# A change to a kernel

A Trainium2 kernel in raw Bass. Each change is traced through the code before it is run; then its result is given, and at the end why.

## The inputs

From the reference program:

~~~python
D_MODEL = 1024
BATCH = 1
SEQ = 256
DEPTH = 2
CHUNK = 64
RMS_EPS = 1e-6
CONV_WIDTH = D_MODEL // 2
SHORT_CONV_K = 3
SB_HEADS = 8
SB_HEAD_DIM = 64
SB_WIDTH = SB_HEADS * SB_HEAD_DIM
Q_BLOCK = 128
EVEN_PROJ = 3 * CONV_WIDTH + 3 * SB_WIDTH
EVEN_MIX = CONV_WIDTH + SB_WIDTH
D_INNER = 2 * D_MODEL
SSM_HEAD_DIM = 64
SSM_HEADS = D_INNER // SSM_HEAD_DIM
SSM_GROUPS = 8
SSM_HPG = SSM_HEADS // SSM_GROUPS
SSM_STATE = 128
SSM_CONV_K = 4
SSM_CONV_DIM = D_INNER + 2 * SSM_GROUPS * SSM_STATE
ODD_PROJ = D_INNER + SSM_CONV_DIM + SSM_HEADS
N_EXPERT_GROUPS = 4
EXPERTS_PER_GROUP = 8
N_EXPERTS = N_EXPERT_GROUPS * EXPERTS_PER_GROUP
TOP_K_EXPERT = 2
EXPERT_FF = 512
MOE_BLOCK = 256
kernel_name = 'hybrid_conv_stickbreak_ssd_hmoe'
~~~

The reference program's inputs, by name, type and shape:

~~~text
x: float32 [1, 256, 1024]
even_w_in: float32 [1, 1024, 3072]
even_conv_w: float32 [1, 3, 512]
even_w_out: float32 [1, 1024, 1024]
odd_in_proj: float32 [1, 1024, 6176]
odd_conv_w: float32 [1, 4, 4096]
odd_conv_b: float32 [1, 4096]
odd_dt_bias: float32 [1, 32]
odd_a_log: float32 [1, 32]
odd_d_skip: float32 [1, 32]
odd_norm_w: float32 [1, 2048]
odd_out_proj: float32 [1, 2048, 1024]
norm_mix: float32 [2, 1024]
norm_ffn: float32 [2, 1024]
router_g_w: float32 [2, 1024, 4]
router_g_b: float32 [2, 4]
router_e_w: float32 [2, 4, 1024, 8]
router_e_b: float32 [2, 4, 8]
expert_w_gate: float32 [2, 32, 1024, 512]
expert_w_up: float32 [2, 32, 1024, 512]
expert_w_down: float32 [2, 32, 512, 1024]
final_norm: float32 [1024]
~~~

## The kernel

This version passes the check below. Parts that the changes do not touch are left out, as marked.

~~~python
from contextlib import ExitStack
import concourse.bass as bass
from concourse import mybir
F32 = mybir.dt.float32
BF16 = mybir.dt.bfloat16
I32 = mybir.dt.int32
ALU = mybir.AluOpType
ACT = mybir.ActivationFunctionType
AX = mybir.AxisListType.X
P = 128
D = 1024
KC = D // P
TT = 2
SEQ = TT * P
EVEN_UNITS = 4
ODD_UNITS = 8
HPG = 4
HD = 64
# ... lines 19 to 24 left out
FF = 512
# ... lines 26 to 31 left out
NORMS = 5
MAXB = SEQ // CAP
EPS = 1e-6
# ... lines 35 to 43 left out
    def link(self, ins):
        ins.then_inc(self.sem, 1)
        self.n += 1
        self.eng.wait_ge(self.sem, self.base + self.n)
SEMS = """
x_in0 x_in1 par_vec par_conv par_head par_row par_wr fnorm_in out_stored
consts_pool
c0_in c1_in c2_in wo_in
# ... lines 52 to 59 stand in the diff
cs_copied cs_out csr_in seg_done decay_done cb_done xst_done xdt_done y_done yz_done yss_done yms_done yguess mix1_done
logits route_d route_e mask_done ranks table_done pos_t pg_done
# ... lines 62 to 64 left out
def trunk_program(nc, x, even_w_in, even_conv_w, even_w_out, odd_in_proj, odd_conv_w, odd_conv_b,
# ... lines 66 to 68 left out
    with ExitStack() as ctx:
# ... lines 70 to 73 left out
        S = {n: ctx.enter_context(nc.semaphore(n)) for n in SEMS}
        h = sb("h", [P, TT, D])
        hs = sb("hs", [P, TT, KC, P])
        hnT = sb("hnT", [P, KC, SEQ])
        w_gu = [sb(f"w_gu{s}", [P, 2, KC, FF]) for s in range(2)]
        w_dn = [sb(f"w_dn{s}", [P, FF // P, D]) for s in range(2)]
# ... lines 80 to 85 stand in the diff
        lower = sb("lower", [P, P])
        strict = sb("strict", [P, P])
        ones = sb("ones", [P, P])
# ... lines 89 to 93 left out
        minus_half = sb("minus_half", [P, TT])
        turned = sb("turned", [NE, NE // QUAD, 2 * QUAD - 1])
        nmix = sb("nmix", [P, 2, KC])
        nffn = sb("nffn", [P, 2, KC])
        conv_raw = sb("conv_raw", [P, P])
        vec_raw = sb("vec_raw", [60, P])
        conv_cols = sb("conv_cols_sb", [P, P])
        vec_cols = sb("vec_cols", [P, 60])
# ... lines 102 to 108 left out
        st = sb("st", [P, 6, TT])
# ... lines 110 to 117 left out
            def take(*shape, rows=P):
                n = 1
                for k in shape:
                    n *= k
                v = arena[0:rows, at[0]:at[0] + n]
                at[0] += n
                assert at[0] <= limit, at[0]
                if len(shape) == 2:
                    v = v.rearrange("p (a b) -> p a b", a=shape[0])
                if len(shape) == 3:
                    v = v.rearrange("p (a b c) -> p a b c", a=shape[0], b=shape[1])
                return v
            return take
# ... lines 131 to 141 stand in the diff
        sz = [take(2, SEQ) for _ in range(2)]
        xT = [take(2, SEQ) for _ in range(2)]
        bcT = [take(2, SEQ) for _ in range(2)]
# ... lines 145 to 154 left out
        take = carve(XDN)
# ... lines 156 to 175 left out
        ov_cum, ov_ids, ov_base = take(NE), take(OV_LIST), take(OV_LIST)
# ... lines 177 to 184 stand in the diff
        sums = st[:, 0:4, :].rearrange("p a t -> p (a t)").rearrange("p (t a) -> p t a", t=TT)
        fnorm = hnT[:, 0:4, :].rearrange("p a b -> p (a b)")
        y_out = w_c[0][:, :, :, :].rearrange("p k a b -> p (k a b)").rearrange("p (t d) -> p t d", t=TT)
        acc = ps("acc", [P, 4, 512])
        pa, pb, wa, wb = (ps(n, [P, 512]) for n in ("pa", "pb", "wa", "wb"))
        BANKS = [pa, pb, wa, wb]
        pa2, pb2 = (b[:, :].rearrange("p (a b) -> p a b", a=2) for b in (pa, pb))
# ... lines 192 to 194 left out
        o_XG = pb[:, 0:256].rearrange("p (k s) -> p k s", k=KC)
        Y_ps = wb[:, 256:512]
        GU = [b[:, 0:256].rearrange("p (g n) -> p g n", g=2) for b in (wa, pa)]
# ... lines 198 to 204 stand in the diff
        cs_d = nc.dram_tensor("cs_rows", (HEADS, SEQ), F32, kind="Internal").ap()
# ... lines 206 to 222 stand in the diff
                if c < 2:
                    first = u * 256 + (0, XB0)[c]
                    sp_.dma_start(w_c[c][:, :, :, :].rearrange("p k a b -> p k (a b)"),
                                  w_in_o[:, :, first:first + 256]).then_inc((S["c0_in"], S["c1_in"])[c], 16)
                else:
# ... lines 228 to 234 stand in the diff
                    sp_.wait_ge(S["decay_done"], g)
                sp_.dma_start(csr, cs_d[HPG * g:HPG * g + HPG, :].partition_broadcast(P)).then_inc(S["csr_in"], 16)
            def expert_part(l, e, part, after=None):
                s = SLOT[e]
                if after is not None:
                    sp_.wait_ge(S["dn_done" if part == 2 else "gu_done"], after + 1)
                w = (expert_w_gate, expert_w_up, expert_w_down)[part][l, ds(e, 1), :, :]
                if part < 2:
                    sp_.dma_start(w_gu[s][:, part], w.rearrange("a (p k) f -> p (a k) f", k=KC)
                                  ).then_inc((S["gu_in0"], S["gu_in1"], S["gu_in2"])[s], 16)
                else:
                    sp_.dma_start(w_dn[s][:, :, :], w.rearrange("a (j p) n -> p (a j) n", p=P)
                                  ).then_inc((S["dn_in0"], S["dn_in1"], S["dn_in2"])[s], 16)
# ... lines 248 to 264 left out
            def expert_stream(l):
                for e in range(3, NE):
# ... lines 267 to 271 left out
                    for part in range(3):
# ... lines 273 to 295 stand in the diff
            for c in (2, 1, 0):
# ... lines 297 to 303 left out
            for g in range(ODD_UNITS - 1):
# ... lines 305 to 310 left out
                if g + 2 < ODD_UNITS:
                    expert_part(1, (1, 1, 1, 0, 0, 0)[g], g % 3, (NE - 2, NE - 2, NE - 2, NE - 1, NE - 1, NE - 1)[g])
            rows_odd(ODD_UNITS - 1)
            sp_.wait_ge(S["z1_done"], ODD_UNITS)
# ... lines 315 to 321 stand in the diff
            for t in range(TT):
# ... lines 323 to 326 left out
        def _(pool):
            chain = Chain(pool, S["pool_chain"])
# ... lines 329 to 344 left out
            nc.gpsimd.affine_select(out=lower[:, :], in_=ones[:, :], compare_op=ALU.is_ge, fill=0.0,
# ... lines 346 to 353 stand in the diff
            chain = Chain(act, S["act_chain"])
            def af(*a, **k):
                return nc.scalar.activation(*a, **k)
            act.preload_act_table_set("natural_log_exp_and_others")
            act.dma_start(nmix[:, :, :], norm_mix.rearrange("l (p k) -> p l k", k=KC)).then_inc(S["par_vec"], 16)
            act.dma_start(conv_raw[:, :], odd_conv_w[0].rearrange("k (t c) -> (k t) c", c=P)).then_inc(S["par_conv"], 16)
            act.dma_start(vec_raw[0:32, :], odd_conv_b[0].rearrange("(t c) -> t c", c=P)).then_inc(S["par_conv"], 16)
            act.dma_start(vec_raw[32:48, :], odd_norm_w[0].rearrange("(t c) -> t c", c=P)).then_inc(S["par_conv"], 16)
            act.dma_start(vec_raw[48:60, :], even_conv_w[0].rearrange("k (t c) -> (k t) c", c=P)).then_inc(S["par_conv"], 16)
            def late_params():
                act.dma_start(nffn[:, :, :], norm_ffn.rearrange("l (p k) -> p l k", k=KC)).then_inc(S["par_wr"], 16)
                for l in range(2):
                    act.dma_start(wr[:, l, :, 0:NG],
                                  router_g_w[l].rearrange("(p k) g -> p k g", k=KC)).then_inc(S["par_wr"], 16)
                    for g in range(NG):
                        act.dma_start(wr[:, l, :, NG + EPG * g:NG + EPG * g + EPG],
                                      router_e_w[l, g].rearrange("(p k) e -> p k e", k=KC)).then_inc(S["par_wr"], 16)
# ... lines 371 to 375 left out
                act.dma_start(wdt[:, :, :], w_in_o[:, :, DT0:DT0 + HEADS]).then_inc(S["par_head"], 16)
# ... lines 377 to 447 stand in the diff
                if j == 0:
# ... lines 449 to 453 left out
            def overflow(k):
                act.wait_ge(S["ov_gu"], k + 1)
                af(o_eg, GU[0][:, 0, :], ACT.Exp, scale=-1.0).then_inc(S["ov_exp"], 1)
                act.wait_ge(S["ov_ht"], k + 1)
                af(o_hT, HT_ps, ACT.Copy).then_inc(S["ov_htc"], 1)
                act.wait_ge(S["ov_dn"], k + 1)
                af(o_y, Y_ps, ACT.Copy).then_inc(S["ov_yc"], 1)
            def moe(l):
# ... lines 462 to 467 left out
                af(ee[:, :, 0:5], dd[:, :, 0:5], ACT.Exp).then_inc(S["route_e"], 1)
                act.wait_ge(S["pos_t"], l + 1)
                af(PG, wa[0:NE, :], ACT.Copy).then_inc(S["pg_done"], 1)
# ... lines 471 to 538 left out
            af(w0, dtw, ACT.Exp).then_inc(S["alog_exp"], 1)
# ... lines 540 to 543 left out
            for g in range(ODD_UNITS):
                more = g + 1 < ODD_UNITS
# ... lines 546 to 556 left out
        def _(dve):
            chain = Chain(dve, S["dve_chain"])
            v = nc.vector
            link = chain.link
            def newton(r, x, tmp):
                link(v.tensor_tensor(tmp, r, r, ALU.mult))
# ... lines 563 to 586 stand in the diff
            for m in range(2 * QUAD - 1):
                v.tensor_copy(turned[:, :, m:m + 1], ident[0:NE, (QUAD - 1 - m) % QUAD:NE:QUAD].unsqueeze(2))
            v.memset(ch[:, 0:2], 0.0)
# ... lines 590 to 649 stand in the diff
                    return a.unsqueeze(2).to_broadcast([P, TT, n])
# ... lines 651 to 657 left out
            def route(l):
# ... lines 659 to 673 left out
                v.tensor_tensor(dd[:, :, 4:5], m2.unsqueeze(2), m1.unsqueeze(2), ALU.subtract).then_inc(S["route_d"], 1)
# ... lines 675 to 835 left out
            def odd_unit(g, p, more):
# ... lines 837 to 879 left out
                v.tensor_scalar(ms, wb[:, 0:SEQ], 1.0 / 256, EPS, ALU.mult, ALU.add).then_inc(S["yms_done"], 1)
                if more:
                    odd_x_silu(g + 1, 1 - p)
                    odd_bc_taps(g + 1)
# ... lines 884 to 890 stand in the diff
                                                 rg, ALU.mult, ALU.mult)
# ... lines 892 to 904 left out
        def _(pe):
            mm = nc.tensor.matmul
            def zero_acc():
                for b in range(4):
                    ins = mm(acc[:, b, :], zero_bf[:, 0:P], zero_bf[:, :], start=True, stop=True,
# ... lines 910 to 917 stand in the diff
                            o = BANKS[b][:, 256 * j + P * t:256 * j + P * t + P]
                            ins = nc.tensor.transpose(o, hs[:, t, 2 * b + j, :], ident[:, :])
                    ins.then_inc(S["hs_t"], 1)
# ... lines 921 to 929 stand in the diff
                return ins
            def project(dst, w, j, used=None):
                for k in range(KC):
                    ins = mm(dst, w[:, k, j, :], hnT[:, k, :], start=(k == 0), stop=(k == KC - 1))
                return ins
            def out_project(m, u):
                pe.wait_ge(S["wo_in"], (u + 1) * 16)
                for t in range(TT):
                    for n in range(4):
                        for j in range(2):
                            ins = mm(acc[:, 2 * t + n // 2, 256 * (n % 2):256 * (n % 2) + 256], m[:, j, P * t:P * t + P],
# ... lines 941 to 1021 stand in the diff
                    pe.wait_ge(S["par_wr"], 15 * 16)
                pe.wait_ge(S["h_part"], 4 * (2 * l + 1))
                by_tile(2 * l + 1, [acc[:, t, 0:NG + NE] for t in range(TT)], wr[:, l]).then_inc(S["logits"], 1)
# ... lines 1025 to 1029 left out
                mm(pb[:, 2 * NE:3 * NE], ones[:, :], mask[:, 1, :], start=False, stop=True).then_inc(S["ranks"], 1)
# ... lines 1031 to 1036 left out
            def rows_of(e, l):
# ... lines 1038 to 1040 left out
                mm(B_ps[:, :], sel, PG, start=True, stop=True).then_inc(S["b_done"], 1)
# ... lines 1042 to 1103 left out
            def moe(l):
# ... lines 1105 to 1108 left out
                for e in range(NE):
# ... lines 1110 to 1125 left out
                    nc.tensor.transpose(HT_ps, hb, ident[:, :]).then_inc(S["ht_done"], 1)
# ... lines 1127 to 1138 left out
                down_of(l, NE - 1)
# ... lines 1140 to 1159 stand in the diff
            def odd_c(g):
                project(pa[:, SEQ:], w_c[2], 1).then_inc(S["bc_done"], 1)
            transposes(2)
            pe.wait_ge(S["par_head"], 4 * 16)
            pe.wait_ge(S["h_part"], 8)
            by_tile(2, [acc[:, t, 0:HEADS] for t in range(TT)], wdt).then_inc(S["dt_raw"], 1)
# ... lines 1166 to 1171 left out
            mm(wb[:, 64:96], ones[:, :], dta[:, 0, :], start=True, stop=True).then_inc(S["cum_done"], 1)
# ... lines 1173 to 1176 left out
            def odd_scores(g, p):
# ... lines 1178 to 1186 left out
                mm(wa[:, SEQ:384], bt[:, P:], ct[:, P:], start=True, stop=True).then_inc(S["cb_done"], 1)
# ... lines 1188 to 1201 left out
            def odd_ss(g):
                pe.wait_ge(S["yz_done"], g + 1)
                for j in range(2):
                    ins = mm(wb[:, 0:SEQ], ones[:, :], sq[:, j, :], start=(j == 0), stop=(j == 1))
# ... lines 1206 to 1212 stand in the diff
                    odd_c0(g + 1)
# ... lines 1214 to 1246 left out
~~~

## The check

Each version is built for the chip and then run in the instruction-level simulator with its race detector on. The run must end, and the outputs must be finite and agree with the reference within bounds. A version can fail by a data race, a semaphore race, a deadlock, NaN or inf, wrong values, a read of memory that it has not written, or a refusal by the build. The simulator fills memory that was never written with NaN and refuses most reads of bytes that still belong to an earlier tile.

## Change 1, to the kernel above

~~~diff
--- before.py
+++ after.py
@@ -52,8 +52,10 @@
 gu_in0 gu_in1 gu_in2 dn_in0 dn_in1 dn_in2
 dve_chain act_chain pool_chain ovf_chain
 conv_raw_t conv_cols
+x_sq x_ms x_rstd x_hs x_t x_hnt_dve x_hnt_act
+wv_in0 wv_in1 wqk_in0 wqk_in1 wch_in wgb_in we_in
+v_done v_copied qk_done qk_copied gch_done hid_copied ch_done conv_done gb_done gb_used eo
 sum_sq mean_sq rstd hs_dve hs_act hs_t hnt_dve hnt_act h_part oproj_t0 y_ready
-gc_hid hid_copied ch_done gb_q gb_copied q_copied k_v kv_copied conv_done
 z_done z_copied z_log sp_done r_done att_in att_exp att_done av_done av_copied oproj
 dt_raw dt_pre dt_exp dt_ln dt_a cum_done cum_used dtw_done alog_exp
 z1_done z1_exp z1_silu x1_done x1_tap x1_conv x1_exp x1_silu bc_done bc_tap bc_conv bc_exp bc_silu
@@ -80,6 +82,11 @@
         w_x = sb("w_x", [P, 4, 2 * D])
         w_c = [w_x[:, j, :].rearrange("p (k a b) -> p k a b", k=KC, a=2) for j in range(3)]
         w_o = w_x[:, 3, :].rearrange("p (j n) -> p j n", j=2)
+        we_o = w_x[:, :, :].rearrange("p a (b n) -> p (a b) n", n=D)
+        we_qk, we_ch = (w_gu[i][:, :, :, :].rearrange("p a b f -> p (a b f)").rearrange(
+            "p (k a f) -> p k a f", k=KC, a=2) for i in range(2))
+        we_v, we_gb = (w_dn[i][:, :, :].rearrange("p j n -> p (j n)").rearrange("p (k f) -> p k f", k=KC)
+                       for i in range(2))
         w_gu.append(w_x[:, :, :].rearrange("p (g a) (k f) -> p g (a k) f", g=2, k=KC // 2))
         ident = sb("ident", [P, P])
         upper = sb("upper", [P, P])
@@ -131,11 +138,11 @@
         take = carve(XDN)
         qS = [take(SEQ) for _ in range(2)]
         kS = [take(SEQ) for _ in range(2)]
-        vS = [take(TT, P) for _ in range(2)]
-        hidS, gbS, ch = take(SEQ), take(SEQ), take(SEQ + 2)
-        cacc = take(SEQ)
-        zS, lS, sp, att = take(2, 384), take(2, 384), take(2, 384), take(2, 384)
-        mix = [take(2, SEQ) for _ in range(2)]
+        vA = take(TT, 4 * P)
+        hidS, ch = take(SEQ), take(SEQ + 2)
+        zS, lS, sp = take(2, 384), take(2, 384), take(2, 384)
+        att = lS
+        mixA = take(2 * EVEN_UNITS, SEQ)
         take = carve(ARENA)
         mix1 = [take(2, SEQ) for _ in range(2)]
         ez = take(2, SEQ)
@@ -177,8 +184,6 @@
         ov_pairs = hnT[:, 4:8, :].rearrange("p a b -> p (a b)").rearrange("p (i e) -> p i e", e=NE)
         squares = hs[:, :, :, :].rearrange("p t k m -> p t (k m)")
         def norm_parts(n):
-            if n == 0:
-                return [(t, slice(0, D)) for t in range(TT)]
             if n % 2:
                 return [(t, slice(512 * c, 512 * c + 512)) for t in range(TT) for c in range(2)]
             return [(t, slice(256 * c, 256 * c + 256)) for c in range(4) for t in range(TT)]
@@ -198,7 +203,7 @@
         HT_ps = wb[:, 0:P]
         w_in_e = even_w_in[0].rearrange("(p k) (b m) -> p k b m", k=KC, b=6)
         w_in_o = odd_in_proj[0].rearrange("(p k) n -> p k n", k=KC)
-        w_out_e = even_w_out[0].rearrange("(a c) n -> c a n", a=2)
+        w_out_e = even_w_out[0].rearrange("(j c) n -> c j n", c=P)
         w_out_o = odd_out_proj[0].rearrange("(a c) n -> c a n", c=P)
         h_d = x[0].rearrange("(t p) d -> p t d", p=P)
         out_d = out[0].rearrange("(t p) d -> p t d", p=P)
@@ -206,17 +211,6 @@
         block = ctx.enter_context(nc.Block())
         @block.sync
         def _(sp_):
-            def chunk_even(u, c):
-                blocks = (slice(1, 3), slice(0, 4, 3), slice(4, 6))[c]
-                if u:
-                    sp_.wait_ge((S["gc_hid"], S["gb_q"], S["k_v"])[c], u)
-                sp_.dma_start(w_c[c][:, :, :, :], w_in_e[:, :, blocks, P * u:P * u + P]
-                              ).then_inc((S["c0_in"], S["c1_in"], S["c2_in"])[c], 16)
-            def rows_even(u):
-                if u:
-                    sp_.wait_ge(S["oproj"], u)
-                a = w_out_e[P * u:P * u + P]
-                sp_.dma_start(w_o[:, :, :], a).then_inc(S["wo_in"], 16)
             def chunk_odd(u, c):
                 if u:
                     sp_.wait_ge((S["z1_done"], S["x1_done"], S["bc_done"])[c], u)
@@ -228,7 +222,8 @@
                     bc = w_in_o[:, :, BB0:DT0].rearrange("p k (a n) -> p k a n", a=2)
                     sp_.dma_start(w_c[2][:, :, :, :], bc[:, :, :, u * P:u * P + P]).then_inc(S["c2_in"], 16)
             def rows_odd(g):
-                sp_.wait_ge(S["oproj"], g + EVEN_UNITS)
+                if g:
+                    sp_.wait_ge(S["oproj"], g)
                 sp_.dma_start(w_o[:, :, :], w_out_o[:, 2 * g:2 * g + 2, :]).then_inc(S["wo_in"], 16)
             def decay_rows(g):
                 if g:
@@ -273,23 +268,26 @@
                         expert_part(l, e, part, NE * l + previous(e))
             for t in range(TT):
                 sp_.dma_start(h[:, t, :], h_d[:, t, :]).then_inc((S["x_in0"], S["x_in1"])[t], 16)
-            for c in range(3):
-                chunk_even(0, c)
-            rows_even(0)
-            for c in range(3):
-                chunk_even(1, c)
-            for u in range(2, EVEN_UNITS):
-                for c in range(3):
-                    expert_part(0, u - 2, c)
-                    chunk_even(u, c)
-                rows_even(u - 1)
-            rows_even(EVEN_UNITS - 1)
+            for i in range(2):
+                c = slice(256 * i, 256 * i + 256)
+                sp_.dma_start(we_v[:, :, c], w_in_e[:, :, 5, c]).then_inc(S[("wv_in0", "wv_in1")[i]], 16)
+                sp_.dma_start(we_qk[:, :, :, c], w_in_e[:, :, 3:5, c]).then_inc(S[("wqk_in0", "wqk_in1")[i]], 16)
+            sp_.dma_start(we_ch, w_in_e[:, :, 1:3, :]).then_inc(S["wch_in"], 16)
+            sp_.dma_start(we_gb, w_in_e[:, :, 0, :]).then_inc(S["wgb_in"], 16)
+            sp_.dma_start(we_o, w_out_e).then_inc(S["we_in"], 16)
             expert_part(0, 2, 2)
-            sp_.wait_ge(S["gc_hid"], EVEN_UNITS)
-            sp_.wait_ge(S["gb_q"], EVEN_UNITS)
+            sp_.wait_ge(S["v_done"], 2)
+            expert_part(0, 0, 2)
+            sp_.wait_ge(S["qk_done"], EVEN_UNITS)
+            expert_part(0, 0, 0)
+            expert_part(0, 0, 1)
+            sp_.wait_ge(S["gch_done"], EVEN_UNITS)
+            expert_part(0, 1, 0)
+            expert_part(0, 1, 1)
+            sp_.wait_ge(S["gb_done"], 2)
+            expert_part(0, 1, 2)
+            sp_.wait_ge(S["eo"], 4)
             expert_part(0, 2, 0)
-            sp_.wait_ge(S["k_v"], EVEN_UNITS)
-            sp_.wait_ge(S["oproj"], EVEN_UNITS)
             expert_part(0, 2, 1)
             expert_stream(0)
             sp_.wait_ge(S["gu_done"], OV_AT + 1)
@@ -315,7 +313,7 @@
             sp_.wait_ge(S["x1_done"], ODD_UNITS)
             expert_part(1, 2, 0)
             sp_.wait_ge(S["bc_done"], ODD_UNITS)
-            sp_.wait_ge(S["oproj"], EVEN_UNITS + ODD_UNITS)
+            sp_.wait_ge(S["oproj"], ODD_UNITS)
             expert_part(1, 2, 1)
             expert_part(1, 2, 2)
             expert_stream(1)
@@ -346,8 +344,12 @@
                                     base=0, pattern=[[-1, P]], channel_multiplier=1)
             nc.gpsimd.affine_select(out=strict[:, :], in_=ones[:, :], compare_op=ALU.is_gt, fill=0.0,
                                     base=0, pattern=[[1, P]], channel_multiplier=-1).then_inc(S["consts_pool"], 1)
-            for n in range(NORMS):
-                pool.wait_ge(S["mean_sq"], n + 1)
+            for t in range(TT):
+                pool.wait_ge(S["x_ms"], t + 1)
+                nc.gpsimd.tensor_tensor(st[:, 4, t:t + 1], st[:, 5, t:t + 1], minus_half[:, t:t + 1], ALU.pow
+                                        ).then_inc(S["x_rstd"], 1)
+            for n in range(1, NORMS):
+                pool.wait_ge(S["mean_sq"], n)
                 nc.gpsimd.tensor_tensor(st[:, 4, :], st[:, 5, :], minus_half[:, :], ALU.pow).then_inc(S["rstd"], 1)
         @block.scalar
         def _(act):
@@ -377,71 +379,86 @@
                 act.dma_start(skip_row[:, :], odd_d_skip[0].partition_broadcast(P)).then_inc(S["par_head"], 16)
             def norm(n, wcol):
                 for i, (t, cols) in enumerate(norm_parts(n)):
-                    if n == 0:
-                        act.wait_ge((S["x_in0"], S["x_in1"])[t], 16)
-                    else:
-                        act.wait_ge(S["h_part"], 4 * n - 3 + (i if n % 2 else i // TT))
+                    act.wait_ge(S["h_part"], 4 * n - 3 + (i if n % 2 else i // TT))
                     c = cols.start // (cols.stop - cols.start)
                     ins = af(squares[:, t, cols], h[:, t, cols], ACT.Square, accum_out=sums[:, t, c:c + 1])
                 ins.then_inc(S["sum_sq"], 1)
                 if wcol is None:
                     return
-                act.wait_ge(S["rstd"], n + 1)
+                act.wait_ge(S["rstd"], n)
                 af(hs[:, 1, :, :], h[:, 1, :].rearrange("p (q k) -> p k q", k=KC), ACT.Identity,
                    scale=st[:, 4, 1:2]).then_inc(S["hs_act"], 1)
                 for b in (2, 3):
-                    act.wait_ge(S["hs_t"], 4 * n + b + 1)
+                    act.wait_ge(S["hs_t"], 4 * n + b - 3)
                     for j in range(2):
                         k = 2 * b + j
                         af(hnT[:, k, :], BANKS[b][:, 256 * j:256 * j + 256], ACT.Identity,
                            scale=wcol[:, k:k + 1]).then_inc(S["hnt_act"], 1)
-            def even_c0(u):
-                act.wait_ge(S["gc_hid"], u + 1)
+            def even_norm():
+                for t in range(TT):
+                    act.wait_ge((S["x_in0"], S["x_in1"])[t], 16)
+                    af(squares[:, t, :], h[:, t, :], ACT.Square, accum_out=sums[:, t, 0:1]).then_inc(S["x_sq"], 1)
+                act.wait_ge(S["par_vec"], 16)
+                for t, b in ((0, pb), (1, wb)):
+                    act.wait_ge(S["x_t"], 2 * t + 2)
+                    for j in range(4):
+                        ins = af(hnT[:, 4 + j, P * t:P * t + P], b[:, P * j:P * j + P], ACT.Identity,
+                                 scale=nmix[:, 0, 4 + j:5 + j])
+                    ins.then_inc(S["x_hnt_act"], 1)
+            def even_v(i, bank):
+                act.wait_ge(S["v_done"], i + 1)
+                af(vA[:, :, 256 * i:256 * i + 256], bank, ACT.Copy).then_inc(S["v_copied"], 1)
+            def even_qk(u, bank):
+                act.wait_ge(S["qk_done"], u + 1)
+                af(qS[u % 2], bank[:, 0, :], ACT.Copy, scale=HD ** -0.5)
+                af(kS[u % 2], bank[:, 1, :], ACT.Copy).then_inc(S["qk_copied"], 1)
+            def even_hid(u, bank):
+                act.wait_ge(S["gch_done"], u + 1)
                 if u:
                     act.wait_ge(S["ch_done"], u)
-                af(hidS, pa[:, SEQ:2 * SEQ], ACT.Copy).then_inc(S["hid_copied"], 1)
-            def even_c1(u):
-                act.wait_ge(S["gb_q"], u + 1)
-                if u:
-                    act.wait_ge(S["conv_done"], u)
-                af(gbS, pb[:, 0:SEQ], ACT.Copy).then_inc(S["gb_copied"], 1)
-                af(qS[u % 2], pb[:, SEQ:2 * SEQ], ACT.Copy, scale=HD ** -0.5).then_inc(S["q_copied"], 1)
-            def even_c2(u):
-                act.wait_ge(S["k_v"], u + 1)
-                af(kS[u % 2], pa[:, 0:SEQ], ACT.Copy).then_inc(S["kv_copied"], 1)
-                af(vS[u % 2], pa2[:, 1, :].rearrange("p (t d) -> p t d", t=TT), ACT.Copy).then_inc(S["kv_copied"], 1)
+                af(hidS, bank[:, 1, :], ACT.Copy).then_inc(S["hid_copied"], 1)
             def even_attention_scores(u):
+                act.wait_ge(S["z_done"], u + 1)
                 for hh, w in enumerate((wa, wb)):
-                    act.wait_ge(S["z_done"], 2 * u + hh + 1)
-                    ins = af(zS[:, hh, :], w[:, 0:384], ACT.Copy)
-                    ins.then_inc(S["z_copied"], 1)
-                act.wait_ge(S["z_copied"], 2 * u + 2)
-                chain.link(af(lS, zS, ACT.Abs))
+                    ins = af(lS[:, hh, :], w[:, 0:384], ACT.Abs)
+                chain.link(ins)
                 chain.link(af(lS, lS, ACT.Exp, scale=-1.0))
                 af(lS, lS, ACT.Ln, bias=one_c[:, :]).then_inc(S["z_log"], 1)
+                if u:
+                    act.wait_ge(S["att_in"], u)
+                for hh, w in enumerate((wa, wb)):
+                    ins = af(zS[:, hh, :], w[:, 0:384], ACT.Copy)
+                ins.then_inc(S["z_copied"], 1)
             def even_attention_weights(u):
                 act.wait_ge(S["att_in"], u + 1)
                 af(att, att, ACT.Exp).then_inc(S["att_exp"], 1)
             def even_attention_out(u):
                 act.wait_ge(S["av_done"], u + 1)
-                af(mix[u % 2][:, 1, :], wa[:, 0:SEQ], ACT.Copy).then_inc(S["av_copied"], 1)
-            act.wait_ge(S["par_vec"], 16)
-            norm(0, nmix[:, 0, :])
+                af(mixA[:, EVEN_UNITS + u, :], acc[:, 2 + u % 2, 0:SEQ], ACT.Copy).then_inc(S["av_copied"], 1)
+            even_norm()
+            even_v(0, pb2)
+            even_qk(0, pa2)
+            even_qk(1, pb2)
+            even_attention_scores(0)
             late_params()
-            even_c0(0)
-            even_c1(0)
-            even_c2(0)
-            for u in range(EVEN_UNITS):
-                more = u + 1 < EVEN_UNITS
-                even_attention_scores(u)
-                if more:
-                    even_c0(u + 1)
-                even_attention_weights(u)
-                if more:
-                    even_c1(u + 1)
-                even_attention_out(u)
-                if more:
-                    even_c2(u + 1)
+            even_qk(2, pa2)
+            even_attention_weights(0)
+            even_v(1, pb2)
+            even_attention_out(0)
+            even_attention_scores(1)
+            even_qk(3, pa2)
+            even_attention_weights(1)
+            even_hid(0, pb2)
+            even_attention_out(1)
+            even_attention_scores(2)
+            even_hid(1, pa2)
+            even_attention_weights(2)
+            even_attention_out(2)
+            even_attention_scores(3)
+            even_hid(2, pa2)
+            even_attention_weights(3)
+            even_hid(3, pb2)
+            even_attention_out(3)
             def outputs_of(l, e):
                 q, j = divmod(e, QUAD)
                 act.wait_ge(S["dn_done"], NE * l + e + 1)
@@ -563,24 +580,27 @@
                 link(v.tensor_tensor(tmp, tmp, x, ALU.mult))
                 link(v.tensor_scalar(tmp, tmp, -0.5, 1.5, ALU.mult, ALU.add))
             def norm(n, wcol):
-                dve.wait_ge(S["sum_sq"], n + 1)
-                parts = 1 if n == 0 else 2 if n % 2 else 4
+                dve.wait_ge(S["sum_sq"], n)
+                parts = 2 if n % 2 else 4
                 link(v.tensor_reduce(out=st[:, 5, :], in_=sums[:, :, 0:parts], axis=AX, op=ALU.add))
                 v.tensor_scalar(st[:, 5, :], st[:, 5, :], 1.0 / D, EPS, ALU.mult, ALU.add).then_inc(S["mean_sq"], 1)
-                dve.wait_ge(S["rstd"], n + 1)
+                dve.wait_ge(S["rstd"], n)
                 if wcol is None:
                     return
                 v.tensor_scalar(hs[:, 0, :, :], h[:, 0, :].rearrange("p (q k) -> p k q", k=KC),
                                 st[:, 4, 0:1], None, ALU.mult).then_inc(S["hs_dve"], 1)
                 for b in (0, 1):
-                    dve.wait_ge(S["hs_t"], 4 * n + b + 1)
+                    dve.wait_ge(S["hs_t"], 4 * n + b - 3)
                     v.tensor_tensor(hnT[:, 2 * b:2 * b + 2, :], BANKS[b][:, :].rearrange("p (a b) -> p a b", a=2),
                                     wcol[:, 2 * b:2 * b + 2].unsqueeze(2).to_broadcast([P, 2, SEQ]),
                                     ALU.mult).then_inc(S["hnt_dve"], 1)
             def residual_mixer(l):
                 for t in range(TT):
-                    dve.wait_ge((S["oproj_t0"], S["oproj"])[t], (EVEN_UNITS, EVEN_UNITS + ODD_UNITS)[l])
+                    if l:
+                        dve.wait_ge((S["oproj_t0"], S["oproj"])[t], ODD_UNITS)
                     for n in range(2):
+                        if l == 0:
+                            dve.wait_ge(S["eo"], 2 * t + n + 1)
                         v.tensor_tensor(h[:, t, 512 * n:512 * n + 512], h[:, t, 512 * n:512 * n + 512],
                                         acc[:, 2 * t + n, :], ALU.add).then_inc(S["h_part"], 1)
             dve.wait_ge(S["consts_pool"], 1)
@@ -590,60 +610,82 @@
             v.memset(ov_tot[:, :], 0.0)
             v.memset(table[:, 0:1], 0).then_inc(S["ov_done"], 1)
             v.memset(cnt[:, 0:1], 0.0).then_inc(S["comb_part"], 4)
-            dve.wait_ge(S["conv_raw_t"], 1)
-            v.tensor_copy(conv_cols[:, :], pa[:, 0:P]).then_inc(S["conv_cols"], 1)
-            v.tensor_copy(vec_cols[:, :], pa[:, P:P + 60]).then_inc(S["conv_cols"], 1)
-            dve.wait_ge(S["conv_cols"], 2)
-            def even_ch(u):
-                dve.wait_ge(S["hid_copied"], u + 1)
-                v.tensor_tensor(ch[:, 2:], pa[:, 0:SEQ], hidS, ALU.mult).then_inc(S["ch_done"], 1)
-                dve.wait_ge(S["ch_done"], u + 1)
-            def even_conv(u):
+            def even_norm():
+                for t in range(TT):
+                    dve.wait_ge(S["x_sq"], t + 1)
+                    v.tensor_scalar(st[:, 5, t:t + 1], sums[:, t, 0:1], 1.0 / D, EPS, ALU.mult, ALU.add
+                                    ).then_inc(S["x_ms"], 1)
+                for t in range(TT):
+                    dve.wait_ge(S["x_rstd"], t + 1)
+                    v.tensor_scalar(hs[:, t, :, :], h[:, t, :].rearrange("p (q k) -> p k q", k=KC),
+                                    st[:, 4, t:t + 1], None, ALU.mult).then_inc(S["x_hs"], 1)
+                dve.wait_ge(S["par_vec"], 16)
+                for t, b in ((0, pa), (1, wa)):
+                    dve.wait_ge(S["x_t"], 2 * t + 1)
+                    v.tensor_tensor(hnT[:, 0:4, P * t:P * t + P], b[:, :].rearrange("p (a b) -> p a b", a=4),
+                                    nmix[:, 0, 0:4].unsqueeze(2).to_broadcast([P, 4, P]),
+                                    ALU.mult).then_inc(S["x_hnt_dve"], 1)
+            def conv_columns():
+                dve.wait_ge(S["conv_raw_t"], 1)
+                v.tensor_copy(conv_cols[:, :], acc[:, 3, 0:P]).then_inc(S["conv_cols"], 1)
+                v.tensor_copy(vec_cols[:, :], acc[:, 3, P:P + 60]).then_inc(S["conv_cols"], 1)
+                dve.wait_ge(S["conv_cols"], 2)
+            def even_conv(u, bank):
                 def tap(k):
                     return vec_cols[:, 48 + 4 * k + u:49 + 4 * k + u]
-                link(v.tensor_scalar(cacc, ch[:, 2:], tap(2), None, ALU.mult))
-                link(v.scalar_tensor_tensor(cacc, ch[:, 1:1 + SEQ], tap(1), cacc, ALU.mult, ALU.add))
-                link(v.scalar_tensor_tensor(cacc, ch[:, 0:SEQ], tap(0), cacc, ALU.mult, ALU.add))
-                dve.wait_ge(S["gb_copied"], u + 1)
-                if u >= 2:
-                    dve.wait_ge(S["oproj"], u - 1)
-                v.tensor_tensor(mix[u % 2][:, 0, :], cacc, gbS, ALU.mult).then_inc(S["conv_done"], 1)
+                dve.wait_ge(S["hid_copied"], u + 1)
+                v.tensor_tensor(ch[:, 2:], bank[:, 0, :], hidS, ALU.mult).then_inc(S["ch_done"], 1)
+                dve.wait_ge(S["ch_done"], u + 1)
+                m = mixA[:, u, :]
+                link(v.tensor_scalar(m, ch[:, 2:], tap(2), None, ALU.mult))
+                link(v.scalar_tensor_tensor(m, ch[:, 1:1 + SEQ], tap(1), m, ALU.mult, ALU.add))
+                v.scalar_tensor_tensor(m, ch[:, 0:SEQ], tap(0), m, ALU.mult, ALU.add).then_inc(S["conv_done"], 1)
+            def even_gate(i, bank):
+                dve.wait_ge(S["gb_done"], i + 1)
+                dve.wait_ge(S["conv_done"], 2 * i + 2)
+                m = mixA[:, 2 * i:2 * i + 2, :]
+                v.tensor_tensor(m, m, bank, ALU.mult).then_inc(S["gb_used"], 1)
             def diag(a):
                 return a.rearrange("p h (b l) -> p h b l", l=P)
             def even_softplus(u):
                 dve.wait_ge(S["z_log"], u + 1)
                 if u:
                     dve.wait_ge(S["r_done"], 2 * u)
-                link(v.scalar_tensor_tensor(sp, zS, 0.0, lS, ALU.max, ALU.add))
+                for hh, w in enumerate((wa, wb)):
+                    ins = v.scalar_tensor_tensor(sp[:, hh, :], w[:, 0:384], 0.0, lS[:, hh, :], ALU.max, ALU.add)
+                link(ins)
                 for hh in range(2):
                     d = diag(sp)[:, hh, 0:3:2, :]
-                    ins = v.tensor_tensor(d, d, strict[:, :].unsqueeze(1).to_broadcast([P, 2, P]), ALU.mult)
-                    ins.then_inc(S["sp_done"], 1)
-            def even_weights_in(u):
-                for hh, w in enumerate((wa, wb)):
+                    v.tensor_tensor(d, d, strict[:, :].unsqueeze(1).to_broadcast([P, 2, P]), ALU.mult
+                                    ).then_inc(S["sp_done"], 1)
+            def even_weights(u):
+                dve.wait_ge(S["z_copied"], u + 1)
+                for hh in range(2):
                     dve.wait_ge(S["r_done"], 2 * u + hh + 1)
-                    ins = v.tensor_tensor(att[:, hh, :], zS[:, hh, :], w[:, 0:384], ALU.subtract)
+                    ins = v.tensor_tensor(att[:, hh, :], zS[:, hh, :], acc[:, hh, 0:384], ALU.subtract)
                 link(ins)
                 v.tensor_scalar(att, att, 0.0, None, ALU.min).then_inc(S["att_in"], 1)
-            def even_weights_mask(u):
                 dve.wait_ge(S["att_exp"], u + 1)
                 for hh in range(2):
                     d = diag(att)[:, hh, 0:3:2, :]
                     v.tensor_tensor(d, d, strict[:, :].unsqueeze(1).to_broadcast([P, 2, P]), ALU.mult
                                     ).then_inc(S["att_done"], 1)
-            dve.wait_ge(S["par_vec"], 16)
-            norm(0, nmix[:, 0, :])
-            even_ch(0)
-            even_conv(0)
-            for u in range(EVEN_UNITS):
-                more = u + 1 < EVEN_UNITS
-                even_softplus(u)
-                if more:
-                    even_ch(u + 1)
-                even_weights_in(u)
-                even_weights_mask(u)
-                if more:
-                    even_conv(u + 1)
+            even_norm()
+            conv_columns()
+            even_softplus(0)
+            even_weights(0)
+            even_softplus(1)
+            even_weights(1)
+            even_softplus(2)
+            even_conv(0, pb2)
+            even_weights(2)
+            even_conv(1, pa2)
+            even_softplus(3)
+            even_gate(0, pb2)
+            even_weights(3)
+            even_conv(2, pa2)
+            even_conv(3, pb2)
+            even_gate(1, pa2)
             residual_mixer(0)
             def one_hot_first(dst, src, m, n, tmp):
                 def col(a):
@@ -884,7 +926,8 @@
                 dve.wait_ge(S["yguess"], g + 1)
                 newton(rg, ms, rt)
                 link(v.tensor_tensor(rg, rg, rt, ALU.mult))
-                dve.wait_ge(S["oproj"], g + EVEN_UNITS - 1)
+                if g > 1:
+                    dve.wait_ge(S["oproj"], g - 1)
                 for j in range(2):
                     n = 32 + 2 * g + j
                     ins = v.scalar_tensor_tensor(mix1[p][:, j, :], yz[:, j, :], vec_cols[:, n:n + 1],
@@ -910,8 +953,8 @@
                              skip_group_check=True)
                 return ins
             def transposes(n):
-                pe.wait_ge(S["hs_dve"], n + 1)
-                pe.wait_ge(S["hs_act"], n + 1)
+                pe.wait_ge(S["hs_dve"], n)
+                pe.wait_ge(S["hs_act"], n)
                 for b in range(4):
                     for j in range(2):
                         for t in range(TT):
@@ -921,9 +964,9 @@
             def by_tile(n, dst, w):
                 for b in range(4):
                     if b < 2:
-                        pe.wait_ge(S["hnt_dve"], 2 * n + b + 1)
+                        pe.wait_ge(S["hnt_dve"], 2 * n + b - 1)
                     else:
-                        pe.wait_ge(S["hnt_act"], 4 * n + 2 * b - 2)
+                        pe.wait_ge(S["hnt_act"], 4 * n + 2 * b - 6)
                     for k in (2 * b, 2 * b + 1):
                         for t in range(TT):
                             ins = mm(dst[t], hnT[:, k, P * t:P * t + P], w[:, k, :], start=(k == 0), stop=(k == KC - 1))
@@ -941,81 +984,126 @@
                                      w_o[:, j, 256 * n:256 * n + 256], start=False, stop=False, skip_group_check=True)
                     ins.then_inc((S["oproj_t0"], S["oproj"])[t], 1)
             pe.wait_ge(S["consts_pool"], 1)
-            pe.wait_ge(S["par_conv"], 64)
-            nc.tensor.transpose(pa[:, 0:P], conv_raw[:, :], ident[:, :])
-            nc.tensor.transpose(pa[:, P:P + 60], vec_raw[:, :], ident[0:60, 0:60]).then_inc(S["conv_raw_t"], 1)
-            zero_acc()
-            pe.wait_ge(S["conv_cols"], 2)
-            transposes(0)
-            pe.wait_ge(S["hnt_dve"], 2)
-            pe.wait_ge(S["hnt_act"], 4)
-            def even_c0(u):
-                pe.wait_ge(S["c0_in"], 16 * (u + 1))
+            for t in range(TT):
+                pe.wait_ge(S["x_hs"], t + 1)
+                for b in range(2):
+                    for j in range(4):
+                        ins = nc.tensor.transpose(BANKS[2 * t + b][:, P * j:P * j + P], hs[:, t, 4 * b + j, :],
+                                                  ident[:, :])
+                    ins.then_inc(S["x_t"], 1)
+            def even_v(i, bank):
+                pe.wait_ge(S[("wv_in0", "wv_in1")[i]], 16)
+                for t in range(TT):
+                    if i == 0:
+                        pe.wait_ge(S["x_hnt_dve"], t + 1)
+                        pe.wait_ge(S["x_hnt_act"], t + 1)
+                    for k in range(KC):
+                        ins = mm(bank[:, t, :], hnT[:, k, P * t:P * t + P], we_v[:, k, 256 * i:256 * i + 256],
+                                 start=(k == 0), stop=(k == KC - 1))
+                ins.then_inc(S["v_done"], 1)
+            def even_pair(u, bank, w, done):
+                for a in range(2):
+                    ins = project(bank[:, a, :], w[:, :, a:a + 1, P * u:P * u + P], 0)
+                ins.then_inc(done, 1)
+            def even_qk(u, bank):
+                pe.wait_ge(S[("wqk_in0", "wqk_in1")[u // 2]], 16)
+                even_pair(u, bank, we_qk, S["qk_done"])
+            def even_gch(u, bank):
+                if u == 0:
+                    pe.wait_ge(S["wch_in"], 16)
+                even_pair(u, bank, we_ch, S["gch_done"])
+            def even_gb(i, bank):
+                if i == 0:
+                    pe.wait_ge(S["wgb_in"], 16)
+                for a in range(2):
+                    c = P * (2 * i + a)
+                    ins = project(bank[:, a, :], we_gb[:, :, c:c + P].unsqueeze(2), 0)
+                ins.then_inc(S["gb_done"], 1)
+            def even_scores(u):
+                pe.wait_ge(S["qk_copied"], u + 1)
                 if u:
-                    pe.wait_ge(S["kv_copied"], 2 * u)
-                project(pa[:, 0:SEQ], w_c[0], 0)
-                project(pa[:, SEQ:], w_c[0], 1).then_inc(S["gc_hid"], 1)
-            def even_c1(u):
-                pe.wait_ge(S["c1_in"], 16 * (u + 1))
-                if u:
-                    pe.wait_ge(S["q_copied"], u)
-                project(pb[:, 0:SEQ], w_c[1], 0)
-                project(pb[:, SEQ:], w_c[1], 1).then_inc(S["gb_q"], 1)
-            def even_c2(u):
-                pe.wait_ge(S["c2_in"], 16 * (u + 1))
-                pe.wait_ge(S["ch_done"], u + 1)
-                project(pa[:, 0:SEQ], w_c[2], 0)
-                for t in range(TT):
-                    for k in range(KC):
-                        ins = mm(pa[:, SEQ + P * t:SEQ + P * t + P], hnT[:, k, P * t:P * t + P], w_c[2][:, k, 1, :],
-                                 start=(k == 0), stop=(k == KC - 1))
-                ins.then_inc(S["k_v"], 1)
-            def even_scores(u):
-                pe.wait_ge(S["kv_copied"], 2 * u + 2)
-                pe.wait_ge(S["q_copied"], u + 1)
-                if u:
-                    pe.wait_ge(S["av_copied"], u)
+                    pe.wait_ge(S["z_copied"], u)
+                    pe.wait_ge(S["sp_done"], 2 * u)
                 q, k = qS[u % 2], kS[u % 2]
                 for hh, w in enumerate((wa, wb)):
                     r = slice(HD * hh, HD * hh + HD)
                     mm(w[:, 0:SEQ], k[r, 0:P], q[r, :], start=True, stop=True)
-                    mm(w[:, SEQ:SEQ + P], k[r, P:SEQ], q[r, P:SEQ], start=True, stop=True).then_inc(S["z_done"], 1)
+                    ins = mm(w[:, SEQ:SEQ + P], k[r, P:SEQ], q[r, P:SEQ], start=True, stop=True)
+                ins.then_inc(S["z_done"], 1)
             def even_suffix(u):
                 pe.wait_ge(S["sp_done"], 2 * u + 2)
-                pe.wait_ge(S["z_copied"], 2 * u + 2)
-                for hh, w in enumerate((wa, wb)):
-                    mm(w[:, 0:384], lower[:, :], sp[:, hh, :], start=True, stop=False, skip_group_check=True)
-                    mm(w[:, P:SEQ], ones[:, :], sp[:, hh, SEQ:], start=False, stop=True,
+                if u:
+                    pe.wait_ge(S["att_in"], u)
+                for hh in range(2):
+                    mm(acc[:, hh, 0:384], lower[:, :], sp[:, hh, :], start=True, stop=False, skip_group_check=True)
+                    mm(acc[:, hh, P:SEQ], ones[:, :], sp[:, hh, SEQ:], start=False, stop=True,
                        skip_group_check=True).then_inc(S["r_done"], 1)
             def even_values(u):
                 pe.wait_ge(S["att_done"], 2 * u + 2)
-                vv = vS[u % 2]
+                pe.wait_ge(S["v_copied"], u // 2 + 1)
+                if u > 1:
+                    pe.wait_ge(S["av_copied"], u - 1)
                 for hh in range(2):
-                    o = wa[HD * hh:HD * hh + HD, :]
-                    c = slice(HD * hh, HD * hh + HD)
-                    mm(o[:, 0:SEQ], vv[:, 0, c], att[:, hh, 0:SEQ], start=True, stop=False, skip_group_check=True)
-                    ins = mm(o[:, P:SEQ], vv[:, 1, c], att[:, hh, SEQ:], start=False, stop=True,
+                    o = acc[HD * hh:HD * hh + HD, 2 + u % 2, :]
+                    c = slice(P * u + HD * hh, P * u + HD * hh + HD)
+                    mm(o[:, 0:SEQ], vA[:, 0, c], att[:, hh, 0:SEQ], start=True, stop=False, skip_group_check=True)
+                    ins = mm(o[:, P:SEQ], vA[:, 1, c], att[:, hh, SEQ:], start=False, stop=True,
                              skip_group_check=True)
                 ins.then_inc(S["av_done"], 1)
-            def even_out(u):
-                pe.wait_ge(S["conv_done"], u + 1)
-                pe.wait_ge(S["av_copied"], u + 1)
-                out_project(mix[u % 2], u)
-            even_c0(0)
-            even_c1(0)
-            even_c2(0)
-            for u in range(EVEN_UNITS):
-                more = u + 1 < EVEN_UNITS
-                even_scores(u)
-                if more:
-                    even_c0(u + 1)
-                even_suffix(u)
-                if more:
-                    even_c1(u + 1)
-                even_values(u)
-                if more:
-                    even_c2(u + 1)
-                even_out(u)
+            def even_out():
+                pe.wait_ge(S["we_in"], 16)
+                pe.wait_ge(S["av_copied"], EVEN_UNITS)
+                order = (4, 5, 6, 7, 0, 1, 2, 3)
+                for t in range(TT):
+                    for n in range(4):
+                        for j in order:
+                            if t == 0 and n == 0 and j == 0:
+                                pe.wait_ge(S["gb_used"], 1)
+                            if t == 0 and n == 0 and j == 2:
+                                pe.wait_ge(S["gb_used"], 2)
+                            ins = mm(acc[:, 2 * t + n // 2, 256 * (n % 2):256 * (n % 2) + 256],
+                                     mixA[:, j, P * t:P * t + P], we_o[:, j, 256 * n:256 * n + 256],
+                                     start=(j == order[0]), stop=(j == order[-1]), skip_group_check=True)
+                        if n % 2:
+                            ins.then_inc(S["eo"], 1)
+            even_v(0, pb2)
+            pe.wait_ge(S["par_conv"], 64)
+            nc.tensor.transpose(acc[:, 3, 0:P], conv_raw[:, :], ident[:, :])
+            nc.tensor.transpose(acc[:, 3, P:P + 60], vec_raw[:, :], ident[0:60, 0:60]).then_inc(S["conv_raw_t"], 1)
+            even_qk(0, pa2)
+            pe.wait_ge(S["v_copied"], 1)
+            even_qk(1, pb2)
+            even_scores(0)
+            even_qk(2, pa2)
+            even_suffix(0)
+            pe.wait_ge(S["qk_copied"], 2)
+            even_v(1, pb2)
+            even_values(0)
+            even_scores(1)
+            pe.wait_ge(S["qk_copied"], 3)
+            even_qk(3, pa2)
+            even_suffix(1)
+            pe.wait_ge(S["v_copied"], 2)
+            even_gch(0, pb2)
+            pe.wait_ge(S["conv_cols"], 2)
+            even_values(1)
+            even_scores(2)
+            pe.wait_ge(S["qk_copied"], 4)
+            even_gch(1, pa2)
+            even_suffix(2)
+            pe.wait_ge(S["ch_done"], 1)
+            even_gb(0, pb2)
+            even_values(2)
+            even_scores(3)
+            pe.wait_ge(S["ch_done"], 2)
+            even_gch(2, pa2)
+            even_suffix(3)
+            pe.wait_ge(S["gb_used"], 1)
+            even_gch(3, pb2)
+            even_values(3)
+            pe.wait_ge(S["ch_done"], 3)
+            even_gb(1, pa2)
+            even_out()
             def route(l):
                 transposes(2 * l + 1)
                 if l == 0:
@@ -1140,20 +1228,20 @@
                 combine_of(l, NE // QUAD - 1)
             moe(0)
             def odd_c0(g):
-                pe.wait_ge(S["c0_in"], g * 16 + 16 * (EVEN_UNITS + 1))
+                pe.wait_ge(S["c0_in"], g * 16 + 16)
                 pe.wait_ge(S["bc_silu"], max(g, 1))
                 if g:
                     pe.wait_ge(S["z1_silu"], g)
                 project(pa[:, 0:SEQ], w_c[0], 0)
                 project(pa[:, SEQ:], w_c[0], 1).then_inc(S["z1_done"], 1)
             def odd_c1(g):
-                pe.wait_ge(S["c1_in"], g * 16 + 16 * (EVEN_UNITS + 1))
+                pe.wait_ge(S["c1_in"], g * 16 + 16)
                 if g:
                     pe.wait_ge(S["x1_silu"], g)
                 project(pb[:, 0:SEQ], w_c[1], 0)
                 project(pb[:, SEQ:], w_c[1], 1).then_inc(S["x1_done"], 1)
             def odd_b(g):
-                pe.wait_ge(S["c2_in"], g * 16 + 16 * (EVEN_UNITS + 1))
+                pe.wait_ge(S["c2_in"], g * 16 + 16)
                 if g:
                     pe.wait_ge(S["z1_silu"], g + 1)
                 project(pa[:, 0:SEQ], w_c[2], 0)
@@ -1206,7 +1294,7 @@
                 ins.then_inc(S["yss_done"], 1)
             def odd_out(g, p):
                 pe.wait_ge(S["mix1_done"], g + 1)
-                out_project(mix1[p], g + EVEN_UNITS)
+                out_project(mix1[p], g)
             for g in range(ODD_UNITS):
                 p, more = g % 2, g + 1 < ODD_UNITS
                 if more:
~~~

### Trace

1. Hunks in order.
- SEMS: adds the `x_*`, `w*_in*`, `v_*`, `qk_*`, `gch_done`, `gb_*` and `eo` names; drops nine old ones and re-lists three of them.
- Views: `we_o` over `w_x`; `we_qk`, `we_ch` over `w_gu[0]`, `w_gu[1]`; `we_v`, `we_gb` over `w_dn[0]`, `w_dn[1]`.
- Arena: `vA`, `mixA`, `att = lS`.
- `norm_parts(0)` goes; `w_out_e` is re-split.
- SP: whole-weight loads, new expert gates, `oproj` rebased.
- Pool: per-tile rstd.
- ACT, DVE and PE: even layer rewritten, norm counts shifted by one, odd counts shifted by four.

2. Weight views. `w_gu[i]` holds 2·8·512 = 8192 words, so k=8, a=2 gives f=512. `we_qk` takes blocks 3:5, which are q and k (the old chunks were 1:3, 0 and 3, 4:6). `we_ch` takes 1:3, `we_gb` takes 0 and `we_v` takes 5. `we_o` is [P,8,1024]. Row j·128+c puts conv at j=0..3 and attention at 4..7, which matches `mixA[:, u]` and `mixA[:, EVEN_UNITS + u]`. The layouts agree.

3. Do expert loads overwrite live weights? `w_dn[0]` waits `v_done` 2, `w_gu[0]` waits `qk_done` 4, `w_gu[1]` waits `gch_done` 4, and `w_dn[1]` waits `gb_done` 2. `w_x` waits `eo` 4, the last of four increments in `even_out`. The third down buffer's definition is left out. Each visible overwrite has a wait covering its last reader.

4. Arena. Old: 512+512+512+1026+3072+1024 = 6658 words. New: 512+512+1024+256+258+2304+2048 = 6914. Growth is 256 words (1 KiB per partition). `XDN` is left out, so the limit cannot be formed.

5. First norm. ACT squares into `squares`, an alias of `hs`. DVE passes `x_sq` 1 and 2 before any write to `hs`, so that pair is ordered. Pool computes `st[:,4,t]` after `x_ms` t+1. PE transposes tile 0 to pa and pb, and tile 1 to wa and wb. DVE reads pa at `x_t` 1 and wa at 3; ACT reads pb at 2 and wb at 4. `even_v(0, pb2)` waits both `x_hnt` counts at 1 and then 2, so pb is drained before it is rewritten. Both engines wait `par_vec`.

6. Conv columns go through acc bank 3. DVE copies them after `conv_raw_t`. The first later write there is `even_values(1)`, bank 2+1, behind `conv_cols` 2. The `ch[:, 0:2]` memset precedes these copies on DVE. Ordered.

7. Banks pa and pb.
- pb: v0, qk1 (`v_copied` 1), v1 (`qk_copied` 2), gch0 (`v_copied` 2), gb0 (`ch_done` 1), gch3 (`gb_used` 1).
- pa: qk0, qk2 (scores(0) waited `qk_copied` 1), qk3 (3), gch1 (4), gch2 (`ch_done` 2), gb1 (`ch_done` 3).

DVE reads the ch half only after `hid_copied`, so both halves are released by `ch_done`.

8. Does `att = lS` let ACT overwrite weights that PE still reads? Scores(u+1) on ACT waits `z_done` u+2. PE issues `even_values(u)` before `even_scores(u+1)`, and the Trainium skill's TensorE page says matmuls complete in program order. DVE's own reads precede `att_done`. For `zS`, `act.wait_ge(S["att_in"], u)` covers the previous reader. `sp` is covered by `r_done` 2u. `qS[0]` is rewritten at `qk_done` 3, after scores(0). All hold.

9. Banks wa and wb: PE may rewrite after `z_copied` u and `sp_done` 2u, which covers ACT and DVE. But are the two readers ordered? ACT runs Ln with `z_log`, then `af(zS[:, hh, :], w[:, 0:384], ACT.Copy)`. DVE, past `z_log` u+1, reads `w[:, 0:384]` in `even_softplus`. At u=0 ACT has no wait between. These reads of wa and wb can overlap. The Trainium skill's PSUM page says different engines reading one bank and quadrant together collide on silicon, reads against reads included. Neither read writes PSUM, and the values are stable. Whether this simulator's detector reports a pure read pair is not settled by the printed lines. This stays open.

10. Accumulator banks. Suffix(u) waits `att_in` u before rewriting 0 and 1. Values(u) waits `av_copied` u-1. `even_out` starts after `av_copied` 4, which follows values(3) and hence all DVE reads of banks 0 and 1. Each column group opens with start on j=4 and closes on j=3; n=1 starting in the same bank clears bits but leaves finished n=0 data. `residual_mixer(0)` waits `eo` 2t+n+1, one full bank each. `gb_used` 1 and 2 precede j=0 and j=2.

11. Deadlock, u=0. scores(0), ACT `z_log`, DVE `sp_done` 2, suffix, `r_done` 2, `att_in` 1, ACT exp, `att_done` 2, values(0). ACT's intervening `even_qk(2)` needs `qk_done` 3, which PE issues before suffix(0). Middle, u=2: DVE conv0 needs `hid_copied` 1, which ACT gives before scores2; PE gb0 needs `ch_done` 1, ready. Last: DVE gate0 gives `gb_used` 1, PE gch3 and values(3) follow; ACT hid3 needs `ch_done` 3, DVE conv2 needs `hid_copied` 3; then gb1, gate1, out. No cycle.

12. DVE read-after-write: every conv tap is linked, softplus links before masking, and the gate waits `conv_done` 2i+2. These dependencies have waits.

13. Shifted counts. n=1: `sum_sq` 1, `mean_sq` 1, `rstd` 1, `hs_t` 1..4, `hnt_dve` 1 and 2, `hnt_act` 2 and 4. Odd: `c0_in` g·16+16, `wo_in` (g+1)·16. `mix1` reuse at g=2 waits `oproj` 1 and at g=7 waits 6, the unit two before. `residual_mixer(1)` waits 8. `zero_acc()` goes from the even layer, whose output now uses start flags; the odd layer's call is in lines left out.

14. Weighing. Data flow, counts and progress close. The riskiest new access for values is `lS` reused as `att`, closed by PE order ahead of `z_done`. The one unclosed item is the concurrent ACT and DVE read of wa and wb. It cannot alter simulated values and would fail only as a reported bank conflict. The forecast leans to a pass, with B as the main alternative.

Verdict before the run: it passes the check (chance of passing: 60 in 100).

### Result

The version failed with a data race.

~~~text
PsumBankConflict: PSUM bank conflict (core 0): DVE READ(wa) and the earlier Activation READ(wa) both use PSUM bank 6, partitions 0-31, and nothing orders them: the earlier instruction is Activation instruction #25 and engine DVE is only synchronized with Activation instructions through #24.
Prior Instruction I-737 : ACT Activation out=[dt.float32@arena_set+2562:[[11520, 128], [1, 384]]] in=[dt.float32@wa_set:[[512, 128], [1, 384]], 0, 1, 0] func=ActivationFunctionType.Copy 
Current Instruction I-1889 : DVE TensorScalarPtr wait:S[z_log]>=1 out=[dt.float32@arena_set+4098:[[11520, 128], [1, 384]]] in=[dt.float32@wa_set:[[512, 128], [1, 384]], 0, dt.float32@arena_set+3330:[[11520, 128], [1, 384]]] op0=AluOpType.max reverse0=False op1=AluOpType.add reverse1=False apply_transpose=False is_tensor_scalar_addr=False is_scalar_tensor_tensor=True is_tensor_tensor_scan=False negate_second_output=False 
~~~

## Trying a fix

Step 9 found this pair. The message's bank 6 is wa: ACT's `ACT.Copy` into `zS` is Activation #25, while DVE's softplus read waits `z_log` 1 and is synchronized only through #24. DVE must wait `z_copied` u+1 before its first read, covering both wa and wb.

~~~diff
--- before.py
+++ after.py
@@ -650,4 +650,5 @@
             def even_softplus(u):
                 dve.wait_ge(S["z_log"], u + 1)
+                dve.wait_ge(S["z_copied"], u + 1)
                 if u:
                     dve.wait_ge(S["r_done"], 2 * u)
~~~

`z_copied` rises once per unit, on the wb copy, after the wa copy in ACT order, so both read pairs are ordered. For u above 0 the ACT copy needs `att_in` u, which DVE issues in `even_weights(u - 1)` before `even_softplus(u)`; no cycle arises. No space or count changes. The remaining risk is a second conflict hidden behind this one, or a dependence in lines left out. A pass is expected. Chance of passing: 82 in 100.

The patched version failed with a data race.

~~~text
RaceCondition: Single-core race (core 0)
WRITE(arena) without proper synchronization with prior op READ(arena) which is DVE instruction #68, but this WRITE is only synchronized with DVE instructions through #67.
Prior Instruction I-1985 : DVE TensorScalarPtr wait:S[dve_chain]>=14 out=[dt.float32@arena_set+5378:[[11520, 128], [1, 256]]] in=[dt.float32@arena_set+2304:[[11520, 128], [1, 256]], dt.float32@vec_cols_set+50:[[60, 128], [1, 1]], dt.float32@arena_set+5378:[[11520, 128], [1, 256]]] op0=AluOpType.mult reverse0=False op1=AluOpType.add reverse1=False apply_transpose=False is_tensor_scalar_addr=False is_scalar_tensor_tensor=True is_tensor_tensor_scan=False negate_second_output=False  update:S[conv_done]++1
[cut]
~~~

### A second try, on top of the first

The bank conflict is gone, and a fault it hid now shows; the first cause stands. DVE #68 waits `dve_chain` 14 and reads `vec_cols` column 50, which is 48 + 4·0 + 2, so it is the last tap of `even_conv(2, pa2)`. It reads arena word 2304, where `ch` starts after 512 + 512 + 1024 + 256 words. The message is cut before the writer. Synchronization through #67, the linked tap before it, points to DVE itself: `even_conv(3, pb2)` follows at once and rewrites `ch[:, 2:]`. Its wait on `hid_copied` 4 reaches back only to `ch_done` 3. The change placed these calls back to back. Earlier pairs have linked work between them. The rewrite needs `conv_done` u first, placed in `even_conv` for every later unit.

~~~diff
--- before.py
+++ after.py
@@ -635,4 +635,6 @@
                     return vec_cols[:, 48 + 4 * k + u:49 + 4 * k + u]
                 dve.wait_ge(S["hid_copied"], u + 1)
+                if u:
+                    dve.wait_ge(S["conv_done"], u)
                 v.tensor_tensor(ch[:, 2:], bank[:, 0, :], hidS, ALU.mult).then_inc(S["ch_done"], 1)
                 dve.wait_ge(S["ch_done"], u + 1)
~~~

`conv_done` rises once per unit on the last tap, so count u proves all taps of unit u-1 have read `ch`. DVE issued that tap earlier in its own stream, so the wait cannot deadlock, and no count or space changes. `even_gate` already waits 2 and 4 before its in-place product. The risk left is a later fault in the expert or odd layers, whose waits are partly left out; the printed shifts agree. Chance of passing: 82 in 100.

The patched version passed the check.

The run confirms the two waits together: the patched version passes, though it was not run on a chip. Both remove the reported faults by adding order. The first wait was run alone, and the bank conflict was gone; the second was run only on top of the first. The first wait also makes the `z_copied` wait in `even_weights` redundant. "DVE must wait `z_copied`" is too strong: any order between the two readers would do.

## Why change 1 failed

The deciding rule is in the Trainium skill's PSUM page: accesses by two engines to one bank and quadrant have to be ordered, reads against reads included. Before the change ACT was the only reader of the scores in `wa` and `wb`, and DVE formed `sp` from `zS` after ACT's later work.

The second rule is that a rewrite in SBUF has to be ordered after the last read of the old bytes, on the same engine too, as this check counts it. Before the change, other linked DVE work stood between one unit's last tap and the next rewrite of `ch`. The runs show this second fault only as the check counts it; whether a chip would give wrong data for this read and the later write on one engine is not shown.

A chip would be harmed when the PSUM reads overlap: the page measured a collision error and mostly wrong data for colliding readers. This kernel on a chip is not run.

The trace in hindsight. Step 9 found the exact pair and the missing wait, then left it open because "Neither read writes PSUM, and the values are stable". Step 14 repeated that it "cannot alter simulated values" and chose a pass. Both leaned on stable values, although the page cited in step 9 counts reads against reads as collisions. The failure list does not name bank conflicts, but the result reports this one as a data race.

Step 12 closed too widely. Its "every conv tap is linked" is false: the first two taps are linked, and the last only raises `conv_done`. It looked at reads after writes and did not ask whether a write follows an unfinished read: the last tap reads `ch[:, 0:SEQ]`, and the next call writes `ch[:, 2:]`. So step 14's "The one unclosed item" is false too. The first try's message names the tap as the reader but is cut before the writer; that the writer is the next unit's `ch` product is inferred from the code, and the pass with the second wait bears it out.

To carry over. When a change lets a second engine read a PSUM bank directly, check that its read is ordered with the other engine's reads of that bank, either one first, and not only after the producer of the data. An unordered pair of reads by two engines on one bank and quadrant is a fault even when neither writes it. When calls are moved next to each other, also check that each rewrite of a shared buffer is ordered after the last read before it, by its own wait, by a wait on later work or, on one engine, by an explicit drain; this check asks for that even on one engine.
